# A change to a kernel

A Trainium2 kernel in Tile. Each change is traced through the code before it is run; then its result is given, and at the end why.

## The inputs

From the reference program:

~~~python
D_MODEL = 2048
BATCH = 1
SEQ = 256
DEPTH = 1
HEAD_DIM = 128
N_FOX = 6
N_SB = 6
N_MEM = 4
N_MEM_TOK = 256
D_FF = 5632
CONV_W = 3
BLOCK_Q = 128
N_BRANCH = 3
EPS = 1e-6
FOX_W = N_FOX * HEAD_DIM
SB_W = N_SB * HEAD_DIM
MEM_W = N_MEM * HEAD_DIM
IN_COLS = 3 * FOX_W + N_FOX + 3 * SB_W + MEM_W + N_BRANCH * D_MODEL
kernel_name = 'fox_stickbreak_memory_gated_hybrid'
_drawn_inputs = setup_inputs
def setup_inputs(seed: int = 0) -> dict:
    key = jax.random.key(seed)
    ks = jax.random.split(key, 24)
    f32 = jnp.float32
    nrm = lambda k, shape, fan_in: jax.random.normal(k, shape, f32) * (fan_in ** -0.5)
    gain = lambda k, shape: 1.0 + 0.05 * jax.random.normal(k, shape, f32)
    x = jax.random.normal(ks[0], (BATCH, SEQ, D_MODEL), f32)
    mem = jax.random.normal(ks[1], (BATCH, N_MEM_TOK, D_MODEL), f32)
    b_forget = (jnp.linspace(1.0, 6.0, N_FOX, dtype=f32)[None, :]
                + 0.1 * jax.random.normal(ks[4], (DEPTH, N_FOX), f32))
    return {
        'x': x,
        'mem': mem,
        'g_mix': gain(ks[2], (DEPTH, D_MODEL)),
        'w_in': nrm(ks[3], (DEPTH, D_MODEL, IN_COLS), D_MODEL),
        'b_forget': b_forget,
        'g_q_fox': gain(ks[5], (DEPTH, HEAD_DIM)),
        'g_k_fox': gain(ks[6], (DEPTH, HEAD_DIM)),
        'g_mem': gain(ks[7], (DEPTH, D_MODEL)),
        'w_mem_kv': nrm(ks[8], (DEPTH, D_MODEL, 2 * MEM_W), D_MODEL),
        'g_q_mem': gain(ks[9], (DEPTH, HEAD_DIM)),
        'g_k_mem': gain(ks[10], (DEPTH, HEAD_DIM)),
        'w_br_fox': nrm(ks[11], (DEPTH, FOX_W, D_MODEL), FOX_W),
        'w_br_sb': nrm(ks[12], (DEPTH, SB_W, D_MODEL), SB_W),
        'w_br_mem': nrm(ks[13], (DEPTH, MEM_W, D_MODEL), MEM_W),
        'b_gate': 0.01 * jax.random.normal(ks[14], (DEPTH, N_BRANCH, D_MODEL), f32),
        'w_out': nrm(ks[15], (DEPTH, D_MODEL, D_MODEL), D_MODEL),
        'g_ffn': gain(ks[16], (DEPTH, D_MODEL)),
        'w_up': nrm(ks[17], (DEPTH, D_MODEL, 2 * D_FF), D_MODEL),
        'conv_w': nrm(ks[18], (DEPTH, CONV_W, 2 * D_FF), CONV_W),
        'conv_b': 0.01 * jax.random.normal(ks[19], (DEPTH, 2 * D_FF), f32),
        'w_down': nrm(ks[20], (DEPTH, D_FF, D_MODEL), D_FF),
    }
def setup_inputs(seed=0):
    import zlib
    import numpy as np
    out = dict(_drawn_inputs(seed))
    spreads = {}
    factors = {'g_q_fox': 6.513,
     'g_k_fox': 7.273,
     'g_mem': 8.0,
     'g_q_mem': 8.0,
     'g_k_mem': 8.0,
     'b_gate': 8.0,
     'conv_b': 29.339,
     'g_ffn': 5.923}
    for name, (base, spread) in spreads.items():
        noise = np.random.default_rng([zlib.crc32(name.encode()), seed]).standard_normal(out[name].shape)
        drawn = base * np.exp(spread * noise) if base else spread * noise
        out[name] = __import__('jax').numpy.asarray(drawn.astype(out[name].dtype))
    for name, factor in factors.items():
        out[name] = (out[name] * factor).astype(out[name].dtype)
    return out
~~~

## The kernel

This version passes the check below.

~~~python
from collections import deque
from contextlib import ExitStack
import concourse.bass as bass
import concourse.tile as tile
from concourse import mybir
from concourse.masks import make_identity
from concourse._compat import with_exitstack
F32 = mybir.dt.float32
F32R = mybir.dt.float32r
AF = mybir.ActivationFunctionType
ALU = mybir.AluOpType
AX = mybir.AxisListType
P = 128
S = 256
NT = S // P
D = 2048
KT = D // P
HD = 128
N_FOX, N_SB, N_MEM = 6, 6, 4
FOX_W, SB_W, MEM_W = N_FOX * HD, N_SB * HD, N_MEM * HD
D_FF = 5632
FT = D_FF // P
EPS = 1e-6
SCALE = HD ** -0.5
NEG = -3.0e38
C_LOGIT = 3 * FOX_W
C_SB = C_LOGIT + N_FOX
C_MQ = C_SB + 3 * SB_W
C_GATE = C_MQ + MEM_W
PIECE = 1024
WBUFS = 4
SBUFS = 3
BLOCKS = 15
WINDOW = 2
@with_exitstack
def hybrid_block(
    ctx: ExitStack,
    tc: tile.TileContext,
    x: bass.AP,
    mem: bass.AP,
    g_mix: bass.AP,
    w_in: bass.AP,
    b_forget: bass.AP,
    g_q_fox: bass.AP,
    g_k_fox: bass.AP,
    g_mem: bass.AP,
    w_mem_kv: bass.AP,
    g_q_mem: bass.AP,
    g_k_mem: bass.AP,
    w_br_fox: bass.AP,
    w_br_sb: bass.AP,
    w_br_mem: bass.AP,
    b_gate: bass.AP,
    w_out: bass.AP,
    g_ffn: bass.AP,
    w_up: bass.AP,
    conv_w: bass.AP,
    conv_b: bass.AP,
    w_down: bass.AP,
    out: bass.AP,
):
    nc = tc.nc
    nc.scalar.preload_act_table_set("natural_log_exp_and_others")
    cst = ctx.enter_context(tc.tile_pool(name="cst", bufs=1))
    wp = ctx.enter_context(tc.tile_pool(name="wp", bufs=WBUFS))
    xt_pool = ctx.enter_context(tc.tile_pool(name="xt_pool", bufs=1))
    sm = ctx.enter_context(tc.tile_pool(name="sm", bufs=4))
    pp = ctx.enter_context(tc.tile_pool(name="pp", bufs=8, space=bass.MemoryType.PSUM))
    def bank(name):
        return pp.tile([P, 512], F32, tag="bank", name=name)
    waiting, active = deque(), []
    def later(gen):
        waiting.append(gen)
    def tick():
        while waiting and len(active) < WINDOW:
            active.append([waiting.popleft(), 0])
        for a in list(active):
            if a[1] > 0:
                a[1] -= 1
                continue
            try:
                a[1] = next(a[0]) or 0
            except StopIteration:
                active.remove(a)
    issued = set()
    def until(*names):
        while not issued.issuperset(names):
            yield
    def finish():
        while waiting or active:
            tick()
    def piece(src, a, n, name):
        raw = wp.tile([P, PIECE], F32, tag="raw", name=f"raw_{name}")
        hi = wp.tile([P, PIECE], F32R, tag="hi", bufs=SBUFS, name=f"hi_{name}")
        lo = wp.tile([P, PIECE], F32R, tag="lo", bufs=SBUFS, name=f"lo_{name}")
        m = a * n
        nc.sync.dma_start(raw[:, :m].rearrange("p (a n) -> p a n", a=a), src)
        nc.scalar.copy(hi[:, :m], raw[:, :m])
        nc.vector.tensor_tensor(lo[:, :m], raw[:, :m], hi[:, :m].bitcast(F32), ALU.subtract)
        return (
            hi[:, :m].rearrange("p (a n) -> p a n", a=a),
            lo[:, :m].rearrange("p (a n) -> p a n", a=a),
        )
    def product(x_of, w, nk, n0, n, name, before=None, first_step=2):
        ps = [bank(f"{name}_{t}") for t in range(NT)]
        wv = w.rearrange("(k p) n -> p k n", p=P)
        k = 0
        while k < nk:
            a = min(first_step if k < 2 else 2, nk - k)
            wh, wl = piece(wv[:, k : k + a, n0 : n0 + n], a, n, f"{name}_{k}")
            if before is not None:
                before(k)
            for j in range(a):
                first, last = k + j == 0, k + j == nk - 1
                xk = x_of(k + j)
                for t in range(NT):
                    xh = xk[:, t * P : (t + 1) * P]
                    xl = xk[:, S + t * P : S + (t + 1) * P]
                    o = ps[t][:, :n]
                    nc.tensor.matmul(o, lhsT=xh, rhs=wh[:, j, :], start=first, stop=False)
                    nc.tensor.matmul(o, lhsT=xl, rhs=wh[:, j, :], start=False, stop=False)
                    nc.tensor.matmul(o, lhsT=xh, rhs=wl[:, j, :], start=False, stop=last)
            tick()
            k += a
        return ps
    def split_to(dst, src, g=None):
        if g is None:
            nc.scalar.copy(dst[:, :S], src)
            nc.vector.tensor_tensor(dst[:, S:], src, dst[:, :S].bitcast(F32), ALU.subtract)
        else:
            nc.scalar.activation(dst[:, :S], src, AF.Copy, scale=g)
            nc.vector.scalar_tensor_tensor(
                dst[:, S:], src, g, dst[:, :S].bitcast(F32), ALU.mult, ALU.subtract
            )
    def transposed(dst, src, g, k, name):
        ps = bank(f"{name}_{k}")
        for j in range(2):
            for t in range(NT):
                nc.tensor.transpose(
                    ps[:, j * S + t * P : j * S + (t + 1) * P], src[:, t, (k + j) * P : (k + j + 1) * P], ident
                )
        for j in range(2):
            split_to(dst[:, k + j, :], ps[:, j * S : (j + 1) * S], g(k + j))
    ident = cst.tile([P, P], F32, name="ident")
    make_identity(nc, ident)
    xres = cst.tile([P, NT, D], F32, name="xres")
    xv = x[0].rearrange("(t p) d -> p t d", p=P)
    mv = mem[0].rearrange("(t p) d -> p t d", p=P)
    memres = xt_pool.tile([P, NT, D], F32, tag="xt", name="memres")
    def load_rows(q, srcs, name):
        n = sum(r for _, r in srcs)
        rows = cst.tile([n, P], F32, name=f"rows_{name}")
        at_row = 0
        for src, r in srcs:
            q.dma_start(rows[at_row : at_row + r, :], src)
            at_row += r
        return rows
    def to_columns(rows, dst, name):
        n = rows.shape[0]
        ps = bank(f"cols_{name}")
        nc.tensor.transpose(ps[:, :n], rows, ident[:n, :n])
        nc.vector.tensor_copy(dst, ps[:, :n])
    tiles_of = lambda g: g.rearrange("(k p) -> k p", p=P)
    def mem_piece(k):
        nc.sync.dma_start(memres[:, :, k * P : (k + 2) * P], mv[:, :, k * P : (k + 2) * P])
    rows_mem = load_rows(nc.scalar, [(tiles_of(g_mem[0]), KT)], "mem")
    mem_piece(0)
    rows_mix = load_rows(
        nc.scalar,
        [(tiles_of(g_mix[0]), KT), (tiles_of(g_ffn[0]), KT)] + [(g, 1) for g in (g_q_fox, g_k_fox, g_q_mem, g_k_mem)],
        "mix",
    )
    bfor = cst.tile([P, N_FOX], F32, name="bfor")
    nc.scalar.dma_start(bfor, b_forget[0].partition_broadcast(P))
    taps_rows = [load_rows(nc.scalar, [(tiles_of(r), 2 * FT)], f"taps{j}")
                 for j, r in enumerate((conv_w[0, 0], conv_w[0, 1], conv_w[0, 2], conv_b[0]))]
    ones = cst.tile([P, P], F32, name="ones")
    nc.gpsimd.memset(ones, 1.0)
    upto = cst.tile([P, P], F32, name="upto")
    nc.gpsimd.affine_select(
        upto, ones, pattern=[[1, P]], compare_op=ALU.is_ge, fill=0.0, base=0, channel_multiplier=-1
    )
    after = cst.tile([P, P], F32, name="after")
    nc.gpsimd.affine_select(
        after, ones, pattern=[[-1, P]], compare_op=ALU.is_gt, fill=0.0, base=0, channel_multiplier=1
    )
    qscale = cst.tile([P, 1], F32, name="qscale")
    nc.vector.memset(qscale, SCALE)
    gmem_c = cst.tile([P, KT], F32, name="gmem_c")
    to_columns(rows_mem, gmem_c, "mem")
    gmix_c = cst.tile([P, 2 * KT + 4], F32, name="gmix_c")
    gmem = lambda k: gmem_c[:, k : k + 1]
    gmix = lambda k: gmix_c[:, k : k + 1]
    gffn = lambda k: gmix_c[:, KT + k : KT + k + 1]
    gh = cst.tile([P, 4], F32, name="gh")
    taps = cst.tile([P, 4, 2 * FT], F32, name="taps")
    def constants():
        to_columns(rows_mix, gmix_c, "mix")
        for c, s in enumerate((SCALE, 1.0, SCALE, 1.0)):
            nc.vector.tensor_scalar_mul(gh[:, c : c + 1], gmix_c[:, 2 * KT + c : 2 * KT + c + 1], s)
        yield
        for j in range(4):
            to_columns(taps_rows[j], taps[:, j], f"taps{j}")
            yield
    def rsqrt_mean(dst, ss, n, count, name):
        a = sm.tile([P, 16], F32, tag="nwa", name=f"nwa_{name}")
        t = sm.tile([P, 16], F32, tag="nwt", name=f"nwt_{name}")
        y = sm.tile([P, 16], F32, tag="nwy", name=f"nwy_{name}")
        a, t, y = a[:, :n], t[:, :n], y[:, :n]
        nc.vector.tensor_scalar(a, ss, 1.0 / count, EPS, ALU.mult, ALU.add)
        nc.scalar.activation(t, a, AF.Ln)
        nc.scalar.activation(y, t, AF.Exp, scale=-0.5)
        nc.vector.tensor_tensor(t, y, y, ALU.mult)
        nc.vector.scalar_tensor_tensor(t, t, -0.5, a, ALU.mult, ALU.mult)
        nc.vector.scalar_tensor_tensor(dst, t, 1.5, y, ALU.add, ALU.mult)
    def square_part(ss, src, n, name):
        for t in range(NT):
            junk = sm.tile([P, 512], F32, tag="junk", bufs=2, name=f"junk_{name}_{t}_{n}")
            nc.scalar.activation(
                junk, src[:, t, n * 512 : (n + 1) * 512], AF.Square, accum_out=ss[:, t, n : n + 1]
            )
    def row_rstd(dst, ss, name):
        tot = sm.tile([P, NT], F32, tag="tot", name=f"tot_{name}")
        nc.vector.tensor_reduce(tot, ss, AX.X, ALU.add)
        rsqrt_mean(dst, tot, NT, D, name)
    rstd = cst.tile([P, NT], F32, name="rstd")
    rstd_m = cst.tile([P, NT], F32, name="rstd_m")
    rstd_f = cst.tile([P, NT], F32, name="rstd_f")
    ssm = cst.tile([P, NT, 4], F32, name="ssm")
    ssx = cst.tile([P, NT, 4], F32, name="ssx")
    ssf = cst.tile([P, NT, 4], F32, name="ssf")
    mix = ctx.enter_context(ExitStack())
    op = mix.enter_context(tc.tile_pool(name="op", bufs=1))
    bp = mix.enter_context(tc.tile_pool(name="bp", bufs=BLOCKS))
    gp = mix.enter_context(tc.tile_pool(name="gp", bufs=3))
    def block(name, dt=F32):
        return bp.tile([P, 1024], dt, tag="blk", name=name)
    def heads_of(b):
        return b.rearrange("p (h s) -> p h s", h=4)
    def rows_of(b):
        return b.rearrange("p (t n) -> p t n", t=NT)
    def plain_heads(ps, rs, name):
        y = rows_of(block(f"y_{name}"))
        for t in range(NT):
            nc.scalar.activation(y[:, t], ps[t], AF.Copy, scale=rs[:, t : t + 1])
        return y
    def norm_heads(ps, rs, name):
        y = plain_heads(ps, rs, name)
        ss = sm.tile([P, NT * 4], F32, tag="hss", name=f"hss_{name}")
        for t in range(NT):
            sq = sm.tile([P, 512], F32, tag="junk", bufs=2, name=f"sq_{name}_{t}")
            nc.scalar.activation(sq, y[:, t], AF.Square)
            nc.vector.tensor_reduce(
                ss[:, t * 4 : (t + 1) * 4], sq.rearrange("p (h d) -> p h d", h=4), AX.X, ALU.add
            )
        r = sm.tile([P, NT * 4], F32, tag="hr", name=f"hr_{name}")
        rsqrt_mean(r, ss, NT * 4, HD, name)
        for t in range(NT):
            yt = y[:, t].rearrange("p (h d) -> p h d", h=4)
            nc.vector.tensor_tensor(
                yt, yt, r[:, t * 4 : (t + 1) * 4].unsqueeze(2).to_broadcast([P, 4, HD]), ALU.mult
            )
        return y
    def heads_T(y, dst, gs, delay, name):
        yield delay
        for pr in range(2):
            ps = bank(f"hT_{name}_{pr}")
            for j in range(2):
                for t in range(NT):
                    h = 2 * pr + j
                    nc.tensor.transpose(
                        ps[:, j * S + t * P : j * S + (t + 1) * P], y[:, t, h * HD : (h + 1) * HD], ident
                    )
            out_v = dst[:, 2 * pr : 2 * pr + 2].rearrange("p h s -> p (h s)")
            if gs[pr] is None:
                nc.vector.tensor_copy(out_v, ps)
            else:
                nc.vector.tensor_scalar(out_v, ps, gs[pr], None, ALU.mult)
            if pr == 0:
                yield
        issued.add(name)
    memT = op.tile([P, KT, 2 * S], F32R, tag="ot", name="memT")
    transposed(memT, memres, gmem, 0, "mT")
    def next_mem(k):
        if k == 0:
            for kk in range(2, KT, 2):
                mem_piece(kk)
        if k % 2 == 0 and k + 2 < KT:
            transposed(memT, memres, gmem, k + 2, "mT")
    def mem_squares():
        for j in range(4):
            yield 1
            square_part(ssm, memres, j, "m")
        row_rstd(rstd_m, ssm, "m")
    later(mem_squares())
    ps = product(lambda k: memT[:, k], w_mem_kv[0], KT, 0, MEM_W, "mk", before=next_mem, first_step=1)
    for j in range(4):
        c = slice(j * 512, (j + 1) * 512)
        nc.sync.dma_start(xres[:, :, c], xv[:, :, c])
    finish()
    kmT = heads_of(block("kmT"))
    y = norm_heads(ps, rstd_m, "mk")
    xT = xt_pool.tile([P, KT, 2 * S], F32R, tag="xt", name="xT")
    def x_parts():
        for k in range(0, KT, 2):
            transposed(xT, xres, gmix, k, "xT")
            yield
        for j in range(4):
            square_part(ssx, xres, j, "x")
            yield
        row_rstd(rstd, ssx, "x")
    later(constants())
    later(heads_T(y, kmT, (gh[:, 3:4], gh[:, 3:4]), 2, "mk"))
    tick()
    later(x_parts())
    ps = product(lambda k: memT[:, k], w_mem_kv[0], KT, MEM_W, MEM_W, "mv")
    vm = rows_of(block("vm"))
    for t in range(NT):
        nc.scalar.activation(vm[:, t], ps[t], AF.Copy, scale=rstd_m[:, t : t + 1])
    proj = lambda n0, n, name: product(lambda k: xT[:, k], w_in[0], KT, n0, n, name)
    oT = op.tile([P, N_FOX + N_SB + N_MEM, 2 * S], F32R, tag="ot", name="oT")
    def softmax_rows(dst, src, name):
        nm = sm.tile([P, 1], F32, tag="nm", name=f"nm_{name}")
        nc.vector.tensor_reduce(nm, src, AX.X, ALU.max, negate=True)
        rs = sm.tile([P, 1], F32, tag="rs", name=f"rs_{name}")
        nc.scalar.activation(dst, src, AF.Exp, bias=nm, accum_out=rs)
        nc.vector.reciprocal(rs, rs)
        nc.vector.tensor_scalar(dst, dst, rs, None, ALU.mult)
    def weighted(pT, v, h, oh, o):
        c = slice((h % 4) * HD, (h % 4 + 1) * HD)
        vh = v[h // 4]
        nc.tensor.matmul(o[:, :S], lhsT=vh[:, 0, c], rhs=pT[:, :S], start=True, stop=False)
        nc.tensor.matmul(o[:, P:S], lhsT=vh[:, 1, c], rhs=pT[:, S : S + P], start=False, stop=True)
        split_to(oT[:, oh, :], o[:, :S])
    ps = proj(C_MQ, MEM_W, "mq")
    finish()
    qm = heads_of(block("qm"))
    y = norm_heads(ps, rstd, "mq")
    later(heads_T(y, qm, (gh[:, 2:3], gh[:, 2:3]), 2, "mq"))
    def mem_head(h):
        yield from until("mk", "mq")
        b = block(f"sm_{h}")
        s = b[:, : NT * S].rearrange("p (i s) -> p i s", i=NT)
        pT = b[:, NT * S :].rearrange("p (j s) -> p j s", j=NT)
        sp = bank(f"spm_{h}")
        for i in range(NT):
            nc.tensor.matmul(
                sp[:, i * S : (i + 1) * S], lhsT=qm[:, h, i * P : (i + 1) * P], rhs=kmT[:, h], start=True, stop=True
            )
        for i in range(NT):
            softmax_rows(s[:, i], sp[:, i * S : (i + 1) * S], f"m{h}_{i}")
        yield 2
        tp = bank(f"tpm_{h}")
        for i in range(NT):
            for j in range(NT):
                nc.tensor.transpose(tp[:, j * S + i * P : j * S + (i + 1) * P], s[:, i, j * P : (j + 1) * P], ident)
        nc.vector.tensor_copy(b[:, NT * S :], tp)
        yield
        for j in range(NT):
            nc.tensor.matmul(
                sp[:, :S], lhsT=vm[:, j, h * HD : (h + 1) * HD], rhs=pT[:, j], start=j == 0, stop=j == NT - 1
            )
        split_to(oT[:, N_FOX + N_SB + h, :], sp[:, :S])
    qk = [None] * 3
    vf = [None] * 2
    for c in range(3):
        ps = proj(c * 512, 512, f"f{c}")
        qk[c] = heads_of(block(f"qk_fox{c}"))
        y = norm_heads(ps, rstd, f"f{c}")
        gs = [gh[:, 0:1] if 4 * c + 2 * pr < N_FOX else gh[:, 1:2] for pr in range(2)]
        if c == 0:
            for h in range(N_MEM):
                later(mem_head(h))
        later(heads_T(y, qk[c], gs, 2, f"f{c}"))
    ps = proj(1536, 512, "f3")
    vf[0] = rows_of(block("vf0"))
    for t in range(NT):
        nc.scalar.activation(vf[0][:, t], ps[t], AF.Copy, scale=rstd[:, t : t + 1])
    ps = proj(2048, 262, "f4")
    vf[1] = rows_of(block("vf1"))
    fl = cst.tile([P, NT, N_FOX], F32, name="fl")
    for t in range(NT):
        nc.scalar.activation(vf[1][:, t, :256], ps[t][:, :256], AF.Copy, scale=rstd[:, t : t + 1])
        nc.vector.scalar_tensor_tensor(
            fl[:, t], ps[t][:, 256:262], rstd[:, t : t + 1], bfor, ALU.mult, ALU.add
        )
    lf = cst.tile([P, NT, N_FOX], F32, name="lf")
    ab = cst.tile([P, NT, N_FOX], F32, name="ab")
    cq = cst.tile([P, NT, N_FOX], F32, name="cq")
    nc.scalar.activation(ab, fl, AF.Abs)
    nc.scalar.activation(ab, ab, AF.Exp, scale=-1.0)
    nc.scalar.activation(ab, ab, AF.Ln, bias=1.0)
    nc.vector.scalar_tensor_tensor(lf, fl, 0.0, ab, ALU.min, ALU.subtract)
    def running_sums():
        yield 1
        cps = bank("cps")
        nc.tensor.matmul(cps[:, :N_FOX], lhsT=upto, rhs=lf[:, 0], start=True, stop=True)
        nc.tensor.matmul(cps[:, 8 : 8 + N_FOX], lhsT=ones, rhs=lf[:, 0], start=True, stop=False)
        nc.tensor.matmul(cps[:, 8 : 8 + N_FOX], lhsT=upto, rhs=lf[:, 1], start=False, stop=True)
        nc.vector.tensor_copy(cq[:, 0], cps[:, :N_FOX])
        nc.vector.tensor_copy(cq[:, 1], cps[:, 8 : 8 + N_FOX])
        issued.add("sums")
    def fox_head(h):
        yield from until("sums", "f0", "f1", "f2")
        q, k = qk[h // 4][:, h % 4], qk[(N_FOX + h) // 4][:, (N_FOX + h) % 4]
        b = block(f"fx_{h}")
        cb = b[:, :S].rearrange("p (j s) -> p j s", j=NT)
        ck = b[:, S : 2 * S]
        s = (b[:, 2 * S : 2 * S + P], b[:, 2 * S + P : 3 * S + P])
        pT = b[:, : 3 * P]
        nc.vector.tensor_copy(cb, cq[:, :, h : h + 1].to_broadcast([P, NT, P]))
        yield
        A = bank(f"fa_{h}")
        B = bank(f"fb_{h}")
        for j in range(NT):
            nc.tensor.matmul(A[:, j * P : (j + 1) * P], lhsT=cb[:, j], rhs=ident, start=True, stop=True)
        nc.tensor.matmul(B[:, :P], lhsT=q[:, :P], rhs=k[:, :P], start=True, stop=True)
        nc.tensor.matmul(A[:, S:], lhsT=q[:, P:], rhs=k, start=True, stop=True)
        nc.scalar.copy(ck, A[:, :S])
        for i, sp in enumerate((B[:, :P], A[:, S:])):
            nk = (i + 1) * P
            nc.vector.scalar_tensor_tensor(s[i], sp, cq[:, i, h : h + 1], ck[:, :nk], ALU.add, ALU.subtract)
            nc.gpsimd.affine_select(
                s[i][:, nk - P :], s[i][:, nk - P :], pattern=[[-1, P]], compare_op=ALU.is_ge,
                fill=NEG, base=0, channel_multiplier=1,
            )
            softmax_rows(s[i], s[i], f"f{h}_{i}")
        yield 2
        tp = B[:, P:]
        nc.tensor.transpose(tp[:, :P], s[0], ident)
        nc.tensor.transpose(tp[:, P : 2 * P], s[1][:, :P], ident)
        nc.tensor.transpose(tp[:, 2 * P :], s[1][:, P:], ident)
        nc.vector.tensor_copy(pT, tp)
        yield
        weighted(pT, vf, h, h, A)
    later(running_sums())
    for h in range(N_FOX):
        later(fox_head(h))
    qs = [None] * 3
    vs = [None] * 2
    for c in range(3):
        ps = proj(C_SB + c * 512, 512, f"s{c}")
        qs[c] = heads_of(block(f"qk_sb{c}"))
        y = plain_heads(ps, rstd, f"s{c}")
        gs = [qscale if 4 * c + 2 * pr < N_SB else None for pr in range(2)]
        later(heads_T(y, qs[c], gs, 0, f"s{c}"))
    ps = proj(C_SB + 1536, 512, "s3")
    vs[0] = rows_of(block("vs0"))
    for t in range(NT):
        nc.scalar.activation(vs[0][:, t], ps[t], AF.Copy, scale=rstd[:, t : t + 1])
    ps = proj(C_SB + 2048, 256, "s4")
    vs[1] = rows_of(block("vs1"))
    for t in range(NT):
        nc.scalar.activation(vs[1][:, t, :256], ps[t][:, :256], AF.Copy, scale=rstd[:, t : t + 1])
    W3 = 3 * P
    def diagonal(a):
        for c in (0, S):
            nc.gpsimd.affine_select(
                a[:, c : c + P], a[:, c : c + P], pattern=[[1, P]], compare_op=ALU.is_gt,
                fill=0.0, base=0, channel_multiplier=-1,
            )
    def sb_head(h):
        yield from until("s0", "s1", "s2")
        q, k = qs[h // 4][:, h % 4], qs[(N_SB + h) // 4][:, (N_SB + h) % 4]
        b = block(f"sb_{h}")
        lb, l1 = b[:, :W3], b[:, W3 : 2 * W3]
        Z = bank(f"z_{h}")
        z = Z[:, :W3]
        nc.tensor.matmul(z[:, :S], lhsT=k[:, :P], rhs=q, start=True, stop=True)
        nc.tensor.matmul(z[:, S:], lhsT=k[:, P:], rhs=q[:, P:], start=True, stop=True)
        nc.scalar.activation(lb, z, AF.Abs)
        nc.scalar.activation(lb, lb, AF.Exp, scale=-1.0)
        nc.scalar.activation(lb, lb, AF.Ln, bias=1.0)
        nc.vector.scalar_tensor_tensor(lb, z, 0.0, lb, ALU.min, ALU.subtract)
        nc.vector.tensor_tensor(l1, lb, z, ALU.subtract)
        diagonal(l1)
        yield 2
        r = bank(f"r_{h}")
        nc.tensor.matmul(r[:, :S], lhsT=after, rhs=l1[:, :S], start=True, stop=False)
        nc.tensor.matmul(r[:, P:S], lhsT=ones, rhs=l1[:, S:], start=False, stop=True)
        nc.tensor.matmul(r[:, S:W3], lhsT=after, rhs=l1[:, S:], start=True, stop=True)
        nc.vector.tensor_tensor(lb, lb, r[:, :W3], ALU.add)
        nc.scalar.activation(lb, lb, AF.Exp)
        diagonal(lb)
        yield 1
        weighted(lb, vs, h, N_FOX + h, Z)
    for h in range(N_SB):
        later(sb_head(h))
    mT = [None] * (KT // 2)
    branches = ((w_br_fox, 0, N_FOX, 0), (w_br_mem, N_FOX + N_SB, N_MEM, 2), (w_br_sb, N_FOX, N_SB, 1))
    def merged_T(acc, n):
        yield 1
        for pr in range(2):
            m = block(f"mT_{n}_{pr}", F32R).rearrange("p (j s) -> p j s", j=2)
            tp = bank(f"mt_{n}_{pr}")
            for j in range(2):
                for t in range(NT):
                    c = (2 * pr + j) * P
                    nc.tensor.transpose(tp[:, j * S + t * P : j * S + (t + 1) * P], acc[:, t, c : c + P], ident)
            for j in range(2):
                split_to(m[:, j], tp[:, j * S : (j + 1) * S])
            mT[2 * n + pr] = m
            yield
    for n in range(4):
        n0 = n * 512
        gate = []
        for b in range(3):
            bg = gp.tile([P, 512], F32, tag="bg", name=f"bg_{n}_{b}")
            nc.sync.dma_start(bg, b_gate[0, b, n0 : n0 + 512].partition_broadcast(P))
            ps = proj(C_GATE + b * D + n0, 512, f"g{n}_{b}")
            g = rows_of(block(f"g_{n}_{b}"))
            for t in range(NT):
                nc.vector.scalar_tensor_tensor(g[:, t], ps[t], rstd[:, t : t + 1], bg, ALU.mult, ALU.add)
            if n > 0:
                nc.scalar.activation(g, g, AF.Sigmoid)
            gate.append(g)
        if n == 0:
            finish()
            for g in gate:
                nc.scalar.activation(g, g, AF.Sigmoid)
        acc = rows_of(block(f"acc_{n}"))
        for i, (w, k0, nk, b) in enumerate(branches):
            ps = product(lambda k: oT[:, k0 + k], w[0], nk, n0, 512, f"b{n}_{b}")
            for t in range(NT):
                g = gate[b]
                if i == 0:
                    nc.vector.tensor_tensor(acc[:, t], g[:, t], ps[t], ALU.mult)
                else:
                    nc.vector.tensor_tensor(g[:, t], g[:, t], ps[t], ALU.mult)
                    nc.vector.tensor_tensor(acc[:, t], acc[:, t], g[:, t], ALU.add)
        later(merged_T(acc, n))
    hT = xt_pool.tile([P, KT, 2 * S], F32R, tag="xt", name="hT")
    rb = cst.tile([P, NT, P], F32, name="rb")
    rbc = cst.tile([P, S], F32, name="rbc")
    def hidden_T(n):
        yield
        transposed(hT, xres, gffn, 4 * n, "hT")
        transposed(hT, xres, gffn, 4 * n + 2, "hT")
        square_part(ssf, xres, n, "f")
        yield
        if n == 3:
            row_rstd(rstd_f, ssf, "f")
            nc.vector.tensor_copy(rb, rstd_f.unsqueeze(2).to_broadcast([P, NT, P]))
            yield 2
            rp = bank("rp")
            for t in range(NT):
                nc.tensor.matmul(rp[:, t * P : (t + 1) * P], lhsT=rb[:, t], rhs=ident, start=True, stop=True)
            nc.vector.tensor_copy(rbc, rp[:, :S])
    for n in range(4):
        c = slice(n * 512, (n + 1) * 512)
        ps = product(lambda k: mT[k // 2][:, k % 2], w_out[0], KT, n * 512, 512, f"o{n}")
        for t in range(NT):
            nc.vector.tensor_tensor(xres[:, t, c], xres[:, t, c], ps[t], ALU.add)
        later(hidden_T(n))
    mix.close()
    ff = ctx.enter_context(tc.tile_pool(name="ff", bufs=2))
    aT = ff.tile([P, FT, 2 * S], F32R, bufs=1, name="aT")
    upv = w_up[0].rearrange("(k p) n -> p k n", p=P)
    pads = []
    def padded():
        for i in range(2):
            u = ff.tile([P, S + 2], F32, bufs=1, name=f"u_{i}")
            nc.vector.memset(u[:, 0:2], 0.0)
            pads.append(u)
    ys = {}
    def conv(ps, f, s):
        if not pads:
            padded()
        ct = s * FT + f
        cr = ff.tile([P, S], F32, tag="cr", bufs=2, name=f"cr_{f}_{s}")
        nc.scalar.copy(cr, ps[:, S:])
        u = pads[f % 2]
        nc.vector.tensor_tensor(cr, cr, ps[:, :S], ALU.add)
        nc.vector.tensor_tensor(u[:, 2:], cr, rbc, ALU.mult)
        y = ff.tile([P, S], F32, tag="y", bufs=6, name=f"y_{f}_{s}")
        tap = lambda j: taps[:, j, ct : ct + 1]
        nc.scalar.activation(y, u[:, 2:], AF.Identity, scale=tap(2), bias=tap(3))
        nc.vector.scalar_tensor_tensor(y, u[:, 1 : S + 1], tap(1), y, ALU.mult, ALU.add)
        nc.vector.scalar_tensor_tensor(y, u[:, 0:S], tap(0), y, ALU.mult, ALU.add)
        if s == 0:
            nc.scalar.activation(y, y, AF.Silu)
            ys[f] = y
        else:
            g = ys.pop(f)
            nc.vector.tensor_tensor(g, g, y, ALU.mult)
            split_to(aT[:, f, :], g)
        return
        yield
    for f0 in range(0, FT, 4):
        for s in range(2):
            ps = [bank(f"u{f0 + i}_{s}") for i in range(4)]
            c0 = s * D_FF + f0 * P
            for k in range(0, KT, 2):
                hi, lo = piece(upv[:, k : k + 2, c0 : c0 + 512], 2, 512, f"u{f0}_{s}_{k}")
                for j in range(2):
                    first, last = k + j == 0, k + j == KT - 1
                    for i in range(4):
                        c = slice(i * P, (i + 1) * P)
                        nc.tensor.matmul(ps[i], lhsT=hi[:, j, c], rhs=hT[:, k + j, :], start=first, stop=False)
                        nc.tensor.matmul(
                            ps[i][:, :S], lhsT=lo[:, j, c], rhs=hT[:, k + j, :S], start=False, stop=last
                        )
                tick()
            for i in range(4):
                later(conv(ps[i], f0 + i, s))
    ov = out[0].rearrange("(t p) d -> p t d", p=P)
    for n in range(4):
        c = slice(n * 512, (n + 1) * 512)
        ps = product(lambda k: aT[:, k], w_down[0], FT, n * 512, 512, f"d{n}")
        for t in range(NT):
            o = sm.tile([P, 512], F32, tag="junk", bufs=2, name=f"o_{n}_{t}")
            nc.vector.tensor_tensor(o, xres[:, t, c], ps[t], ALU.add)
            nc.scalar.dma_start(ov[:, t, c], o)
_INS = [
    'x', 'mem', 'g_mix', 'w_in', 'b_forget', 'g_q_fox', 'g_k_fox', 'g_mem', 'w_mem_kv', 'g_q_mem', 'g_k_mem',
    'w_br_fox', 'w_br_sb', 'w_br_mem', 'b_gate', 'w_out', 'g_ffn', 'w_up', 'conv_w', 'conv_b', 'w_down',
]
_OUTS = [((1, 256, 2048), 'float32')]
def kernel(**inputs):
    import numpy as _np
    import concourse.bacc as _bacc
    import concourse.tile as _tile
    from concourse import mybir as _mybir
    from concourse.bass_utils import run_bass_kernel_spmd as _run
    nc = _bacc.Bacc("TRN2", target_bir_lowering=False, num_devices=1)
    arrays, args = {}, []
    for name in _INS:
        a = _np.ascontiguousarray(inputs[name])
        arrays[f"in_{name}_dram"] = a
        args.append(nc.dram_tensor(f"in_{name}_dram", a.shape, _mybir.dt.from_np(a.dtype), kind="ExternalInput").ap())
    for i, (shape, dtype) in enumerate(_OUTS):
        dt = _mybir.dt.from_np(_np.dtype(dtype))
        args.append(nc.dram_tensor(f"out_{i}_dram", shape, dt, kind="ExternalOutput").ap())
    with _tile.TileContext(nc) as tc:
        hybrid_block(tc, *args)
    r = _run(nc, [arrays], core_ids=[0])
    got = tuple(r.results[0][f"out_{i}_dram"] for i in range(len(_OUTS)))
    return got[0]
~~~

## The check

Each version is built for the chip and then run in the instruction-level simulator with its race detector on. The run must end, and the outputs must be finite and agree with the reference within bounds. A version can fail by a data race, a semaphore race, a deadlock, NaN or inf, wrong values, a read of memory that it has not written, or a refusal by the build. The simulator fills memory that was never written with NaN and refuses most reads of bytes that still belong to an earlier tile. Tile gives a tile its slot at its first write; tiles of one tag take their slots in the order in which the code first writes them, while other ready work may be reordered; a deadlock over slots is found when the kernel is built. The race detector takes semaphore waits and drains, with what follows from them, as order. Queue order serves between TensorE's matmuls and transposes, except in the row-tile case below; on another engine it does not order a compute instruction's write after an earlier compute instruction's read, whatever the distance. It also counts as data races, when nothing orders them, two engines on one PSUM bank and 32-partition quadrant, reads included; two matmuls from different row tiles of one tiling mode into one bank and quadrant; and two Pool instructions in which different Q7 cores both read or both write the same 16 partitions, the cores being counted from each operand's start partition. A wait on an engine's compute instruction covers its earlier compute instructions. Most reads of SBUF or PSUM bytes last written under another tensor's name are refused, padding included.

## Change 1, to the kernel above

~~~diff
--- before.py
+++ after.py
@@ -29,8 +29,9 @@
 C_GATE = C_MQ + MEM_W
 PIECE = 1024
 WBUFS = 4
-SBUFS = 3
-BLOCKS = 15
+SBUFS = 4
+PINNED = 3
+BLOCKS = 14
 WINDOW = 2
 @with_exitstack
 def hybrid_block(
@@ -89,14 +90,18 @@
     def finish():
         while waiting or active:
             tick()
+    pinned = [True]
+    def pin(ins):
+        if pinned[0]:
+            tc.keep_in_program_order(ins)
     def piece(src, a, n, name):
         raw = wp.tile([P, PIECE], F32, tag="raw", name=f"raw_{name}")
         hi = wp.tile([P, PIECE], F32R, tag="hi", bufs=SBUFS, name=f"hi_{name}")
         lo = wp.tile([P, PIECE], F32R, tag="lo", bufs=SBUFS, name=f"lo_{name}")
         m = a * n
         nc.sync.dma_start(raw[:, :m].rearrange("p (a n) -> p a n", a=a), src)
-        nc.scalar.copy(hi[:, :m], raw[:, :m])
-        nc.vector.tensor_tensor(lo[:, :m], raw[:, :m], hi[:, :m].bitcast(F32), ALU.subtract)
+        pin(nc.scalar.copy(hi[:, :m], raw[:, :m]))
+        pin(nc.vector.tensor_tensor(lo[:, :m], raw[:, :m], hi[:, :m].bitcast(F32), ALU.subtract))
         return (
             hi[:, :m].rearrange("p (a n) -> p a n", a=a),
             lo[:, :m].rearrange("p (a n) -> p a n", a=a),
@@ -110,16 +115,18 @@
             wh, wl = piece(wv[:, k : k + a, n0 : n0 + n], a, n, f"{name}_{k}")
             if before is not None:
                 before(k)
-            for j in range(a):
+            order = [(j, t) for j in range(a) for t in range(NT)]
+            if k + a == nk:
+                order.sort(key=lambda jt: jt[1])
+            for j, t in order:
                 first, last = k + j == 0, k + j == nk - 1
                 xk = x_of(k + j)
-                for t in range(NT):
-                    xh = xk[:, t * P : (t + 1) * P]
-                    xl = xk[:, S + t * P : S + (t + 1) * P]
-                    o = ps[t][:, :n]
-                    nc.tensor.matmul(o, lhsT=xh, rhs=wh[:, j, :], start=first, stop=False)
-                    nc.tensor.matmul(o, lhsT=xl, rhs=wh[:, j, :], start=False, stop=False)
-                    nc.tensor.matmul(o, lhsT=xh, rhs=wl[:, j, :], start=False, stop=last)
+                xh = xk[:, t * P : (t + 1) * P]
+                xl = xk[:, S + t * P : S + (t + 1) * P]
+                o = ps[t][:, :n]
+                nc.tensor.matmul(o, lhsT=xh, rhs=wh[:, j, :], start=first, stop=False)
+                nc.tensor.matmul(o, lhsT=xl, rhs=wh[:, j, :], start=False, stop=False)
+                nc.tensor.matmul(o, lhsT=xh, rhs=wl[:, j, :], start=False, stop=last)
             tick()
             k += a
         return ps
@@ -128,9 +135,11 @@
             nc.scalar.copy(dst[:, :S], src)
             nc.vector.tensor_tensor(dst[:, S:], src, dst[:, :S].bitcast(F32), ALU.subtract)
         else:
-            nc.scalar.activation(dst[:, :S], src, AF.Copy, scale=g)
-            nc.vector.scalar_tensor_tensor(
-                dst[:, S:], src, g, dst[:, :S].bitcast(F32), ALU.mult, ALU.subtract
+            pin(nc.scalar.activation(dst[:, :S], src, AF.Copy, scale=g))
+            pin(
+                nc.vector.scalar_tensor_tensor(
+                    dst[:, S:], src, g, dst[:, :S].bitcast(F32), ALU.mult, ALU.subtract
+                )
             )
     def transposed(dst, src, g, k, name):
         ps = bank(f"{name}_{k}")
@@ -159,21 +168,13 @@
         n = rows.shape[0]
         ps = bank(f"cols_{name}")
         nc.tensor.transpose(ps[:, :n], rows, ident[:n, :n])
-        nc.vector.tensor_copy(dst, ps[:, :n])
+        pin(nc.vector.tensor_copy(dst, ps[:, :n]))
     tiles_of = lambda g: g.rearrange("(k p) -> k p", p=P)
     def mem_piece(k):
         nc.sync.dma_start(memres[:, :, k * P : (k + 2) * P], mv[:, :, k * P : (k + 2) * P])
     rows_mem = load_rows(nc.scalar, [(tiles_of(g_mem[0]), KT)], "mem")
     mem_piece(0)
-    rows_mix = load_rows(
-        nc.scalar,
-        [(tiles_of(g_mix[0]), KT), (tiles_of(g_ffn[0]), KT)] + [(g, 1) for g in (g_q_fox, g_k_fox, g_q_mem, g_k_mem)],
-        "mix",
-    )
     bfor = cst.tile([P, N_FOX], F32, name="bfor")
-    nc.scalar.dma_start(bfor, b_forget[0].partition_broadcast(P))
-    taps_rows = [load_rows(nc.scalar, [(tiles_of(r), 2 * FT)], f"taps{j}")
-                 for j, r in enumerate((conv_w[0, 0], conv_w[0, 1], conv_w[0, 2], conv_b[0]))]
     ones = cst.tile([P, P], F32, name="ones")
     nc.gpsimd.memset(ones, 1.0)
     upto = cst.tile([P, P], F32, name="upto")
@@ -195,12 +196,23 @@
     gh = cst.tile([P, 4], F32, name="gh")
     taps = cst.tile([P, 4, 2 * FT], F32, name="taps")
     def constants():
+        rows_mix = load_rows(
+            nc.sync,
+            [(tiles_of(g_mix[0]), KT), (tiles_of(g_ffn[0]), KT)]
+            + [(g, 1) for g in (g_q_fox, g_k_fox, g_q_mem, g_k_mem)],
+            "mix",
+        )
+        nc.sync.dma_start(bfor, b_forget[0].partition_broadcast(P))
+        taps_rows = block("taps_rows")[: 2 * FT, : 4 * P].rearrange("c (j p) -> c j p", p=P)
+        nc.sync.dma_start(taps_rows[:, :3], conv_w[0].rearrange("j (c p) -> c j p", p=P))
+        nc.sync.dma_start(taps_rows[:, 3], tiles_of(conv_b[0]))
+        yield 2
         to_columns(rows_mix, gmix_c, "mix")
         for c, s in enumerate((SCALE, 1.0, SCALE, 1.0)):
             nc.vector.tensor_scalar_mul(gh[:, c : c + 1], gmix_c[:, 2 * KT + c : 2 * KT + c + 1], s)
         yield
         for j in range(4):
-            to_columns(taps_rows[j], taps[:, j], f"taps{j}")
+            to_columns(taps_rows[:, j], taps[:, j], f"taps{j}")
             yield
     def rsqrt_mean(dst, ss, n, count, name):
         a = sm.tile([P, 16], F32, tag="nwa", name=f"nwa_{name}")
@@ -216,8 +228,10 @@
     def square_part(ss, src, n, name):
         for t in range(NT):
             junk = sm.tile([P, 512], F32, tag="junk", bufs=2, name=f"junk_{name}_{t}_{n}")
-            nc.scalar.activation(
-                junk, src[:, t, n * 512 : (n + 1) * 512], AF.Square, accum_out=ss[:, t, n : n + 1]
+            tc.keep_in_program_order(
+                nc.scalar.activation(
+                    junk, src[:, t, n * 512 : (n + 1) * 512], AF.Square, accum_out=ss[:, t, n : n + 1]
+                )
             )
     def row_rstd(dst, ss, name):
         tot = sm.tile([P, NT], F32, tag="tot", name=f"tot_{name}")
@@ -280,43 +294,69 @@
                 yield
         issued.add(name)
     memT = op.tile([P, KT, 2 * S], F32R, tag="ot", name="memT")
-    transposed(memT, memres, gmem, 0, "mT")
-    def next_mem(k):
-        if k == 0:
-            for kk in range(2, KT, 2):
-                mem_piece(kk)
-        if k % 2 == 0 and k + 2 < KT:
-            transposed(memT, memres, gmem, k + 2, "mT")
-    def mem_squares():
-        for j in range(4):
-            yield 1
-            square_part(ssm, memres, j, "m")
-        row_rstd(rstd_m, ssm, "m")
-    later(mem_squares())
-    ps = product(lambda k: memT[:, k], w_mem_kv[0], KT, 0, MEM_W, "mk", before=next_mem, first_step=1)
-    for j in range(4):
-        c = slice(j * 512, (j + 1) * 512)
-        nc.sync.dma_start(xres[:, :, c], xv[:, :, c])
-    finish()
-    kmT = heads_of(block("kmT"))
-    y = norm_heads(ps, rstd_m, "mk")
-    xT = xt_pool.tile([P, KT, 2 * S], F32R, tag="xt", name="xT")
-    def x_parts():
-        for k in range(0, KT, 2):
-            transposed(xT, xres, gmix, k, "xT")
-            yield
+    xT = None
+    def x_piece(k):
+        nc.sync.dma_start(xres[:, :, k * P : (k + 2) * P], xv[:, :, k * P : (k + 2) * P])
+    def x_squares():
         for j in range(4):
             square_part(ssx, xres, j, "x")
             yield
         row_rstd(rstd, ssx, "x")
-    later(constants())
-    later(heads_T(y, kmT, (gh[:, 3:4], gh[:, 3:4]), 2, "mk"))
-    tick()
-    later(x_parts())
-    ps = product(lambda k: memT[:, k], w_mem_kv[0], KT, MEM_W, MEM_W, "mv")
+    kv = [[bank(f"kv_{c}_{t}") for t in range(NT)] for c in range(2)]
+    kvw = w_mem_kv[0].rearrange("(k p) n -> p k n", p=P)
+    def kv_part(k, c, wh, wl):
+        for t in range(NT):
+            xh, xl = memT[:, k, t * P : (t + 1) * P], memT[:, k, S + t * P : S + (t + 1) * P]
+            o = kv[c][t]
+            nc.tensor.matmul(o, lhsT=xh, rhs=wh, start=k == 0, stop=False)
+            nc.tensor.matmul(o, lhsT=xl, rhs=wh, start=False, stop=False)
+            nc.tensor.matmul(o, lhsT=xh, rhs=wl, start=False, stop=k == KT - 1)
+    for k in range(KT):
+        if k == 0:
+            halves = []
+            for c in range(2):
+                halves.append(piece(kvw[:, :1, c * 512 : (c + 1) * 512], 1, 512, f"kv0_{c}"))
+                if c == 0:
+                    transposed(memT, memres, gmem, 0, "mT")
+                    mem_piece(2)
+        else:
+            wh, wl = piece(kvw[:, k : k + 1, :], 1, 1024, f"kv{k}")
+            halves = [(wh[:, :, c * 512 : (c + 1) * 512], wl[:, :, c * 512 : (c + 1) * 512]) for c in range(2)]
+        pinned[0] = k < PINNED
+        if k == 0:
+            kv_part(k, 0, halves[0][0][:, 0], halves[0][1][:, 0])
+        if k == 1:
+            for kk in (4, 6):
+                mem_piece(kk)
+        if 2 <= k < 6:
+            mem_piece(2 * k + 4)
+        if k == 3:
+            later(constants())
+        if 5 <= k < 9:
+            square_part(ssm, memres, k - 5, "m")
+        if k >= 6:
+            if k < 14:
+                x_piece(2 * (k - 6))
+        if k < 7:
+            transposed(memT, memres, gmem, 2 * k + 2, "mT")
+        if k == 9:
+            row_rstd(rstd_m, ssm, "m")
+            xT = xt_pool.tile([P, KT, 2 * S], F32R, tag="xt", name="xT")
+        if k >= 9:
+            transposed(xT, xres, gmix, 2 * (k - 9), "xT")
+        for c in range(1 if k == 0 else 0, 2):
+            kv_part(k, c, halves[c][0][:, 0], halves[c][1][:, 0])
+        tick()
+    transposed(xT, xres, gmix, 14, "xT")
+    while waiting or active:
+        tick()
+    kmT = heads_of(block("kmT"))
+    y = norm_heads(kv[0], rstd_m, "mk")
     vm = rows_of(block("vm"))
     for t in range(NT):
-        nc.scalar.activation(vm[:, t], ps[t], AF.Copy, scale=rstd_m[:, t : t + 1])
+        nc.scalar.activation(vm[:, t], kv[1][t], AF.Copy, scale=rstd_m[:, t : t + 1])
+    later(x_squares())
+    later(heads_T(y, kmT, (gh[:, 3:4], gh[:, 3:4]), 2, "mk"))
     proj = lambda n0, n, name: product(lambda k: xT[:, k], w_in[0], KT, n0, n, name)
     oT = op.tile([P, N_FOX + N_SB + N_MEM, 2 * S], F32R, tag="ot", name="oT")
     def softmax_rows(dst, src, name):
@@ -413,7 +453,7 @@
         A = bank(f"fa_{h}")
         B = bank(f"fb_{h}")
         for j in range(NT):
-            nc.tensor.matmul(A[:, j * P : (j + 1) * P], lhsT=cb[:, j], rhs=ident, start=True, stop=True)
+            nc.tensor.transpose(A[:, j * P : (j + 1) * P], cb[:, j], ident)
         nc.tensor.matmul(B[:, :P], lhsT=q[:, :P], rhs=k[:, :P], start=True, stop=True)
         nc.tensor.matmul(A[:, S:], lhsT=q[:, P:], rhs=k, start=True, stop=True)
         nc.scalar.copy(ck, A[:, :S])
@@ -544,7 +584,7 @@
             yield 2
             rp = bank("rp")
             for t in range(NT):
-                nc.tensor.matmul(rp[:, t * P : (t + 1) * P], lhsT=rb[:, t], rhs=ident, start=True, stop=True)
+                nc.tensor.transpose(rp[:, t * P : (t + 1) * P], rb[:, t], ident)
             nc.vector.tensor_copy(rbc, rp[:, :S])
     for n in range(4):
         c = slice(n * 512, (n + 1) * 512)
@@ -609,8 +649,12 @@
         ps = product(lambda k: aT[:, k], w_down[0], FT, n * 512, 512, f"d{n}")
         for t in range(NT):
             o = sm.tile([P, 512], F32, tag="junk", bufs=2, name=f"o_{n}_{t}")
-            nc.vector.tensor_tensor(o, xres[:, t, c], ps[t], ALU.add)
-            nc.scalar.dma_start(ov[:, t, c], o)
+            parts = 2 if n == 3 and t == NT - 1 else 1
+            for i in range(parts):
+                w = 512 // parts
+                oc, xc = slice(i * w, (i + 1) * w), slice(n * 512 + i * w, n * 512 + (i + 1) * w)
+                nc.vector.tensor_tensor(o[:, oc], xres[:, t, xc], ps[t][:, oc], ALU.add)
+                nc.scalar.dma_start(ov[:, t, xc], o[:, oc])
 _INS = [
     'x', 'mem', 'g_mix', 'w_in', 'b_forget', 'g_q_fox', 'g_k_fox', 'g_mem', 'w_mem_kv', 'g_q_mem', 'g_k_mem',
     'w_br_fox', 'w_br_sb', 'w_br_mem', 'b_gate', 'w_out', 'g_ffn', 'w_up', 'conv_w', 'conv_b', 'w_down',
~~~

### Trace

1. The diff, in order.
 - Constants: `SBUFS` 3→4 (tags `hi`, `lo`), `BLOCKS` 15→14 (tag `blk`), new `PINNED = 3`.
 - `pin` wraps ACT/DVE instructions in `piece`, `split_to` and `to_columns`.
 - `product`: the last step's matmuls are sorted by `t`.
 - `rows_mix`, `bfor` and the tap rows now load inside `constants()` on sync; taps go through one `blk` tile.
 - `square_part` always calls `tc.keep_in_program_order`.
 - The two memory products become one k loop over four banks `kv[c][t]`, with mem loads, x loads, squares and both transposes interleaved.
 - Two matmuls by `ident` become `nc.tensor.transpose` (fox `A`, `rp`).
 - The last output tile is stored in two halves.

2. Space. Does one more `hi` and `lo` fit? Per partition, rounding small tiles up to 32 bytes:
 - cst: ident 512, xres 16384, rows_mem and rows_mix 1024, bfor 32, ones/upto/after 1536, qscale 32, gmem_c 64, gmix_c 160, gh 32, taps 1408, rstd three 96, ss three 96, fl/lf/ab/cq 256, rb and rbc 2048. Sum 23680.
 - wp: 12×4096 = 49152. xt: 32768. sm: 768 + 4096 + 640 = 5504. Common sum 111104.
 - mix: 32768 + 14×4096 + 6144 = 96256, giving 207360.
 - ff: aT 90112, pads 2112, cr 2048, y 6144 = 100416, giving 211520.
 
 The Trainium skill's SBUF page leaves about 208 KiB, about 212,800 bytes. The ff phase fits with about 1,300 bytes left. That is tight but under.

3. Blocks. Can 14 slots deadlock, counted in program order?
 - `taps_rows` is taken at the tick of k=3 and last read at the tick of k=10, before `y_mk`, `kmT` and `vm`.
 - End of f1: at most kmT, vm, qm, y_f0, sm_2, sm_3, y_f1, so at most 7.
 - End of s1: at most three qk_fox, two vf, fx_4, fx_5, y_s0, y_s1, so at most 9.
 - First gates: at most three qs, two vs, two sb, then two g, so at most 9. Sb heads take about 18 of the 24 ticks, and `finish()` follows before `acc_0`.
 - n=3: six mT blocks, three gates and acc_3 make 10; acc_2 dies in the first ticks.
 
 The peak is below 14.

4. Banks. The `kv` list holds four of eight banks for the whole loop. Each `transposed` and `to_columns` takes one bank whose readers follow at once, so four slots rotate. Up to the end of k=0 the first writes run: `cols_mem`, `mT_0`, kv_0_0, kv_0_1, `mT_2`, kv_1_0, kv_1_1. Nothing earlier in that order needs something later. After the loop, `norm_heads(kv[0], ...)` and the `vm` copies free the four banks before `proj(C_MQ...)` takes two. No cycle.

5. Does every memT column exist before its matmul? Piece 0 loads before the loop and `transposed(... 0)` runs at k=0; then `if k < 7: transposed(memT, memres, gmem, 2 * k + 2, "mT")` writes 2,3 at k=0, 4,5 at k=1, 14,15 at k=6. Pieces: 2 at k=0; 4 and 6 at k=1; 8, 10, 12, 14 at k=2..5. The transpose of 8 runs at k=3 after its load at k=2; that of 14 at k=6 after k=5. All sources are loaded first.

6. Slot `xt` has one buffer: does anything read memres after xT is written? Squares run at k=5..8, the last covering columns 1536..2047, loaded by k=5; the last mem transpose is at k=6. xT is first written at k=9, after `row_rstd`. Pieces of x load at k=6..13 (0..14); transposes take 0..12 at k=9..15 and 14 after the loop. Piece 12 arrives at k=12, used at k=15. The hand-over holds.

7. `gmix_c` is read at k=9; who writes it? `later(constants())` at k=3; the tick ending k=3 issues the loads and `yield 2`; k=4 and k=5 count down; the tick of k=6 runs `to_columns(rows_mix, ...)` and `gh`. That is before k=9. Taps follow at k=7..10; `bfor` loads at k=3 and is read at f4. `gh` precedes `heads_T` for mk.

8. Tap layout: `[: 2 * FT, : 4 * P]` gives [88, 4, 128]. `conv_w[0].rearrange("j (c p) -> c j p")` is [88, 3, 128], since 11264 = 88×128; row 3 comes from `conv_b`. Each `taps_rows[:, j]` is [88, 128], transposed with `ident[:88, :88]` into 88 columns. All bytes read are written under this tile, contiguous in the last dim.

9. Accumulation in `kv_part`: `start=k == 0` on the first matmul of each bank, stop on the last at k=15. At k=0 half 0 is issued early and the later loop starts at c=1, so no part is doubled. `piece(kvw[:, k:k+1, :], 1, 1024, ...)` uses m=1024, exactly `PIECE`; the halves slice to [P, 512]. Each group owns a bank, so no `first_mm` clears another.

10. The sorted `product` step: with a=2, order becomes (0,0),(1,0),(0,1),(1,1); `first` and `last` still depend on k+j. For each bank j=0 precedes j=1, so stop falls on the final matmul.

11. Transposes in place of matmuls: `cb.T @ ident` and the transpose of `cb` are the same fp32 values. In `A`, could has_written bits hurt? By the PSUM page, an fp32 transpose sets the bits. Later `weighted` opens A[:, :S] with start=True, clearing the bank, and its second matmul adds to columns just set. `A[:, S:]` is one matmul with start=True. Nothing accumulates on stale data.

12. Statistics: `rstd_m` is issued at k=9, before `norm_heads(kv[0], rstd_m, "mk")`. `x_squares` needs five ticks; mq gives eight and `finish()` follows, so `rstd` precedes its reader.

13. Pinning. `tc.keep_in_program_order` is not defined in the printed lines, so its existence and form cannot be tested. If it keeps the named instructions in code order, steps 3 to 6 show code order is feasible, and no cycle comes from it. `pinned[0]` turns false at k=3.

14. The tail: for n=3, t=1 the halves write `o[:, 0:256]` and `o[:, 256:512]`, each added from matching `xres` and `ps` columns and stored to the same columns. Tile orders each store after its add. Full coverage, no overlap.

15. Weighing. No data, order or shape fault appears. The riskiest new access is xT's write over memres at k=9, closed by squares ending at k=8 and the mem transposes at k=6. Residual risk lies in the about 1,300 bytes of space and the unseen pinning call. The forecast is a pass.

Verdict before the run: it passes the check (chance of passing: 84 in 100).

### Result

The version passed the check.

## Why change 1 passed

A near version read memory that it had not written, or went out of bounds:

~~~text
RuntimeError: Attempt to read data for sbuf tensor gmix_c_94 (id: 16) accessed memory that's uninitialized
~~~

From that version to this one:

~~~diff
--- before.py
+++ after.py
@@ -197,5 +197,4 @@
     taps = cst.tile([P, 4, 2 * FT], F32, name="taps")
     def constants():
-        yield 4
         rows_mix = load_rows(
             nc.sync,
~~~

The easiest place to break is the first read of `gmix_c` outside `constants()`. It now comes at k=9, in `transposed(xT, xres, gmix, 2 * (k - 9), "xT")`, while the write sits in a generator that only `tick()` advances.

In the passing version `later(constants())` runs at k=3. The tick ending k=3 issues the loads and returns from `yield 2`; k=4 and k=5 count down; the tick ending k=6 runs `to_columns(rows_mix, gmix_c, "mix")`. The write is therefore traced three trips before the read, and Tile can order the pair.

With `yield 4` first, the tick ending k=3 only sets the count. k=4 to k=7 count down, the tick ending k=8 issues the loads, k=9 and k=10 count down, and `gmix_c` is first written at the tick ending k=11. The read at k=9 precedes it in traced order, so no dependency on that write can exist. The message names `gmix_c_94` as uninitialized; the reader is likely the `split_to` activation with `scale=g` at k=9.

The rule that decides is that a tile's write must be traced before its read. It is inferred from the message, with the trip counts from the code.

On a chip. No chip run of this version is shown, and a pass in the simulator leaves that open.

The trace in hindsight. The forecast was right. Step 7 decided it: it asked who writes `gmix_c` and counted the ticks to k=6, before k=9. The near version's failure is exactly that margin overrun.

The space totals 207360 and 211520, the block count 10, and the k=9 hand-over of `xt` all recount; the block counts 7 and 9 hold as upper bounds.

Step 13 rested on `tc.keep_in_program_order`, whose body is not printed; the pass settles that the build accepts it and that no slot deadlock follows. It also settles that the total in step 2 fits. Step 15 named the write of xT over memres as the riskiest access rather than `gmix_c`.

To carry over. When a change moves a constant's load and write into a generator advanced by ticks, count the ticks from `later` through every `yield` to the write, and compare that trip with the one that traces the first read.
